# A change to a kernel

A Trainium2 kernel in raw Bass for eight cores. Each change is traced through the code before it is run; then its result is given, and at the end why.

## The inputs

From the reference program:

~~~python
D_MODEL = 1024
BATCH = 1
SEQ = 2048
DEPTH = 1
HEAD_DIM = 64
N_HEADS_A = 8
N_KV_HEADS_A = 2
GROUP_A = N_HEADS_A // N_KV_HEADS_A
N_HEADS_B = 8
WINDOW_A = 128
DILATED_PATTERNS = ((128, 1), (512, 4), (2048, 16))
ROPE_THETA = 500000.0
ROPE_DIM = HEAD_DIM // 4
D_FF = 4 * D_MODEL
BLOCK = 128
EPS = 1e-6
WIDTH_QA = N_HEADS_A * HEAD_DIM
WIDTH_KA = N_KV_HEADS_A * HEAD_DIM
WIDTH_B = N_HEADS_B * HEAD_DIM
MIX_WIDTH = WIDTH_QA + WIDTH_B
PROJ_WIDTH = WIDTH_QA + 2 * WIDTH_KA + 3 * WIDTH_B
SPLITS = (WIDTH_QA,
          WIDTH_QA + WIDTH_KA,
          WIDTH_QA + 2 * WIDTH_KA,
          WIDTH_QA + 2 * WIDTH_KA + WIDTH_B,
          WIDTH_QA + 2 * WIDTH_KA + 2 * WIDTH_B)
kernel_name = "hymba_swa_sink_dilated_hybrid"
_drawn_inputs = setup_inputs
def setup_inputs(seed: int = 0) -> dict:
    key = jax.random.key(seed)
    ks = jax.random.split(key, 14)
    f32 = jnp.float32
    x = jax.random.normal(ks[0], (BATCH, SEQ, D_MODEL), f32)
    offsets = jax.random.randint(ks[1], (BATCH, 1), 0, 4096, dtype=jnp.int32)
    positions = offsets + jnp.arange(SEQ, dtype=jnp.int32)[None, :]
    gain = lambda k, n: 1.0 + 0.1 * jax.random.normal(k, (DEPTH, n), f32)
    return {
        "x": x,
        "positions": positions,
        "attn_norm_gain": gain(ks[2], D_MODEL),
        "w_in": jax.random.normal(ks[3], (DEPTH, D_MODEL, PROJ_WIDTH), f32) * D_MODEL ** -0.5,
        "q_norm_a": gain(ks[4], HEAD_DIM),
        "k_norm_a": gain(ks[5], HEAD_DIM),
        "sinks_a": 0.5 * jax.random.normal(ks[6], (DEPTH, N_HEADS_A), f32),
        "q_norm_b": gain(ks[7], HEAD_DIM),
        "k_norm_b": gain(ks[8], HEAD_DIM),
        "w_out": jax.random.normal(ks[9], (DEPTH, MIX_WIDTH, D_MODEL), f32) * MIX_WIDTH ** -0.5,
        "mlp_norm_gain": gain(ks[10], D_MODEL),
        "w_up": jax.random.normal(ks[11], (DEPTH, D_MODEL, D_FF), f32) * D_MODEL ** -0.5,
        "w_down": jax.random.normal(ks[12], (DEPTH, D_FF, D_MODEL), f32) * D_FF ** -0.5,
    }
def setup_inputs(seed=0):
    import zlib
    import numpy as np
    out = dict(_drawn_inputs(seed))
    spreads = {}
    factors = {'q_norm_a': 5.175, 'k_norm_a': 4.576, 'sinks_a': 64.0, 'q_norm_b': 6.0, 'k_norm_b': 6.687}
    for name, (base, spread) in spreads.items():
        noise = np.random.default_rng([zlib.crc32(name.encode()), seed]).standard_normal(out[name].shape)
        drawn = base * np.exp(spread * noise) if base else spread * noise
        out[name] = __import__('jax').numpy.asarray(drawn.astype(out[name].dtype))
    for name, factor in factors.items():
        out[name] = (out[name] * factor).astype(out[name].dtype)
    return out
~~~

## The kernel

This version passes the check below. Parts that the changes do not touch are left out, as marked.

~~~python
from contextlib import ExitStack
import concourse.bass as bass
from concourse import mybir
P = 128
F32 = mybir.dt.float32
F32R = mybir.dt.float32r
BF16 = mybir.dt.bfloat16
I32 = mybir.dt.int32
ALU = mybir.AluOpType
ACT = mybir.ActivationFunctionType
AX = mybir.AxisListType
HD = 64
# ... lines 13 to 15 left out
EPS = 1e-6
# ... lines 17 to 22 left out
CORES = 8
SPAN, QUERY_SPANS = 128, 4
# ... lines 25 to 31 stand in the diff
TOK = Q_TILES * P
FAR = (5, 6, 7, 8)
KEYS_B = tuple(FAR + (9, 10) + tuple(range(g + 1)) + (2 + g, 3 + g) for g in range(Q_TILES))
KEYS_A = tuple(tuple(range(g + 1)) + (2 + g, 3 + g) for g in range(Q_TILES))
# ... lines 36 to 38 left out
NORMS = 3
DENS = 4
SLOTS = 4
STAGES_1, STAGES_2 = 3, 4
BLOCKS = 4
IN_PIECES = 2 + 4 * UNITS
OUT_PIECES = (HEADS_A + HEADS_B) * HD // P
# ... lines 46 to 52 stand in the diff
OUT_ORDER = tuple(m for first, end in MIX_PARTS for m in range(first, end))
def wait(eng, sem, count):
    if count > 0:
        eng.wait_ge(sem, count)
# ... lines 57 to 65 left out
def keys_of(gi):
    _, group, _, g = item(gi)
    return (KEYS_B if group == "b" else KEYS_A)[g]
def score_pieces(gi):
    _, group, _, g = item(gi)
# ... lines 71 to 73 left out
CHUNKS_A = LOCAL_TILES
CHUNKS_U = Q_TILES + TILES
CHUNKS = CHUNKS_A + CHUNKS_U * UNITS
def chunk(c):
# ... lines 78 to 94 left out
    before = (w if w < IN_PIECES else w - OUT_PIECES) - SLOTS
# ... lines 96 to 99 left out
GROUPS = [("k_a", 0, 0, 3), ("k_a", 0, 3, 2)]
# ... lines 101 to 109 left out
    kind, u, t0, nt = GROUPS[n]
# ... lines 111 to 113 left out
def attention_beats(gis):
# ... lines 115 to 120 left out
    for n, (gi, k) in enumerate(blocks):
        at, last = gis.index(gi), k == len(in_blocks(keys_of(gi))) - 1
# ... lines 123 to 136 left out
    for n, beat in enumerate(beats[ahead:]):
        gaps[first + n * (last - first + 1) // (len(beats) - ahead)] += beat
# ... lines 139 to 173 stand in the diff
            g[15] += turn_group("k_a", 0, 3)
            g[17] += turn_group("q", 0, 0, 1)
# ... lines 176 to 187 left out
        for at, group in norms.items():
# ... lines 189 to 216 left out
    for k, beat in enumerate(beats):
# ... lines 218 to 226 left out
        elif k > scored and len(out[1]) > 1:
            tail.append(out[1].pop(0))
    tail += out[1][:-1] + [("turn_m", 1, 2), ("turn_h", 0, 0), ("turn_h", 0, 1)]
    tail += [out[1][-1], ("h", 1), ("up", 0), ("turn_h", 1, 0), ("turn_h", 1, 1), ("up", 1)]
# ... lines 231 to 237 stand in the diff
    ROW_B = [P * len(KEYS_B[g]) for g in range(Q_TILES)]
    FAR_W = P * len(FAR)
    FIRST, REST = slice(0, D // 2), slice(D // 2, D)
    NEAR_W = [r - FAR_W for r in ROW_B]
    steps = schedule()
    use = turn_uses(steps)
    mlp_pieces = mlp_order(w_up.shape[0])
    with ExitStack() as ctx:
        def sb(name, shape, dt=F32):
            return ctx.enter_context(nc.sbuf_tensor(name, shape, dt))
        def sem(name):
            return ctx.enter_context(nc.semaphore(name))
        def psum(name, shape):
            return ctx.enter_context(nc.psum_tensor(name, shape, F32))
        stage = sb("w_stage", [P, STAGES_1, D])
        mix = sb("mix", [P, Q_TILES, D])
        kT_b = sb("kT_b", [P, 2, TILES * P], F32R)
# ... lines 255 to 260 stand in the diff
        far = sb("far_mask_rows", [P, FAR_W], BF16)
        near = sb("near_mask_rows", [P, sum(NEAR_W)])
        a_rows = sb("a_mask_rows", [P, a_mask.shape[1]], BF16)
        probs = [sb(f"probs{k}", [P, max(ROW_B)]) for k in range(PROBS)]
        pT = sb("probsT", [P, 2, BLOCKS * P])
        raw = h[:].rearrange("p t (s d) -> p (t s) d", d=HD)
# ... lines 267 to 272 stand in the diff
        posf = sb("posf", [P, TILES])
        frq = sb("frq", [P, ROPE_HALF])
# ... lines 275 to 282 stand in the diff
        den = sb("den", [P, DENS])
# ... lines 284 to 294 stand in the diff
        w_landed = [sem(f"w_landed{b}") for b in range(STAGES_1)]
        w_hi_done, w_lo_done = sem("w_hi_done"), sem("w_lo_done")
        x_begun, w_begun = sem("x_begun"), [sem(f"w_begun{w}") for w in range(2)]
# ... lines 298 to 303 stand in the diff
        g_sq_done, g_var_done, g_ln_done, g_root_done = (sem(f"g_{k}_done") for k in ("sq", "var", "ln", "root"))
        g_link, pool_link, qk_ready = sem("g_link"), sem("pool_link"), sem("qk_ready")
        t_done, t_hi_done = sem("t_done"), sem("t_hi_done")
        t_free = [sem(f"t_free{b}") for b in range(2)]
        s_done, s_read = sem("s_done"), sem("s_read")
        sink_in, exp_done = sem("sink_in"), sem("exp_done")
        pv_done, den_done, o_read = sem("pv_done"), sem("den_done"), sem("o_read")
        out_done, own_landed, h_ready, hg_ready = sem("out_done"), sem("own_landed"), sem("h_ready"), sem("hg_ready")
# ... lines 312 to 319 left out
        hi_seq = {s: k for k, s in enumerate(s for s in use if s[0] != "turn_p")}
        p_turns = [s[1:] for s in use if s[0] == "turn_p"]
        p_slot = {s: k % 2 for k, s in enumerate(p_turns)}
        previous_p = {s: p_turns[k - 2] for k, s in enumerate(p_turns) if k >= 2}
# ... lines 324 to 331 stand in the diff
            tu = use[s]
            eng.wait_ge(t_free[tu % 2], tu // 2 + 1)
        def x_tile(j):
            return probs[j % X_RING][:, 0:D]
        def last_turn(gi):
            return use["turn_p", gi, len(in_blocks(keys_of(gi))) - 1]
        def x_batch(t):
            return next(b for b, (first, end) in enumerate(X_BATCHES) if first <= t < end)
# ... lines 340 to 343 left out
        def scaled(w, cols):
            blocks = stage[:, w % STAGES_1, cols].rearrange("p (k n) -> p k n", n=P)
            k0, k1 = cols.start // P, cols.stop // P
# ... lines 347 to 354 left out
        def pairs(n, b):
            kind, _, t0, nt = GROUPS[n]
            return [raw_slot(kind, t0 + t) + 2 * b for t in range(nt)]
        def qk_parts(n, b):
            kind, _, t0, nt = GROUPS[n]
            own = (slice(0, HD), slice(HD, P))
            out = []
            for e in range(2):
                if kind == "q":
                    hi, lo = (qT[:, 2 * b + e, part, :] for part in range(2))
                    out.append((own[e], [hi[own[e], :], hi[own[1 - e], :]], [lo[own[e], :], lo[own[1 - e], :]]))
                else:
                    keys = (kT_b if kind == "k_b" else kT_a)[:, e, t0 * P:(t0 + nt) * P]
                    out.append((own[e], [keys[own[e], :]], [keys[own[1 - e], :]]))
# ... lines 369 to 377 stand in the diff
            return room[:, MIX_TILES[s[1]], first:end, :]
        def split_blocks(s):
            blocks = BLOCKS
# ... lines 381 to 393 left out
        def neg_mask(gi, k):
            _, group, _, g = item(gi)
# ... lines 396 to 403 left out
        @block.sync
# ... lines 405 to 412 stand in the diff
                sp.dma_start(stage[:, w % STAGES_1, :], source(w)).then_inc(w_landed[w % STAGES_1], 16)
            sp.dma_start(pos[:], positions).then_inc(pos_landed, 16)
            sp.dma_start(attn_gains[:], attn_gain).then_inc(gain_landed, 16)
            for cols, x_sem, w_sems in ((FIRST, x_begun, w_begun), (REST, x_landed[0], w_landed)):
                for w in range(2):
                    sp.dma_start(stage[:, w, cols], w_in[w][:, cols]).then_inc(w_sems[w], 16)
                sp.dma_start(x_tile(0)[:, cols], x[0][:, cols]).then_inc(x_sem, 16)
            load_x(1)
# ... lines 421 to 446 stand in the diff
                load_w(w)
        @block.scalar
        def _(act):
            nc.scalar.preload_act_table_set("trig_and_small")
            def rope():
# ... lines 452 to 454 left out
            def tables():
                nc.scalar.preload_act_table_set("natural_log_exp_and_others")
            def begin_piece(w):
                act.wait_ge(begun_scaled, w + 1)
                nc.scalar.activation(place(w)[0][:, FIRST], stage[:, w, FIRST], ACT.Copy).then_inc(w_hi_begun, 1)
            def round_piece(w):
                cols = REST if w < 2 else slice(0, D)
# ... lines 462 to 464 left out
                    act.wait_ge(w_scaled, w + 1)
# ... lines 466 to 477 stand in the diff
                nc.scalar.activation(x_ln[:, cols], x_var[:, cols], ACT.Ln).then_inc(x_ln_done, 1)
                act.wait_ge(x_ln_done, b + 1)
                nc.scalar.activation(x_root[:, cols], x_ln[:, cols], ACT.Exp, scale=-0.5).then_inc(x_root_done, 1)
            def split(*s):
                act.wait_ge(t_done, use[s] + 1)
                nc.scalar.activation(split_target(s, xT_hi), split_blocks(s), ACT.Copy).then_inc(t_hi_done, 1)
            def read_chunk(c):
                kind, u, t = chunk(c)
                act.wait_ge(proj_done, c + 1)
                act.wait_ge(x_inv_done, x_batch(t) + 1)
                width = 4 if kind == "q" else 2
                if kind != "kv_a" and u:
                    n = next(n for n, g in enumerate(GROUPS) if g[0] == ("q" if kind == "q" else "k_b")
                             and g[1] == u - 1 and g[2] <= t < g[2] + g[3])
                    for b in range(2 if kind == "q" else 1):
                        act.wait_ge(t_done, use["turn_qk", n, b] + 1)
                elif kind == "kv_b" and raw_slot("k_b", t) >= RAW_KA:
                    act.wait_ge(t_done, use["turn_qk", GROUP_AT["k_a", 0, 3], 0] + 1)
                first = raw_slot({"q": "q", "kv_b": "k_b", "kv_a": "k_a"}[kind], t)
                nc.scalar.activation(raw[:, first:first + width, :],
                                     proj_ps[:, c % 2, 0:width * HD].rearrange("p (h d) -> p h d", d=HD), ACT.Copy,
                                     scale=x_inv[:, t:t + 1]).then_inc(raw_out, 1)
            def norm_root(n):
# ... lines 501 to 504 left out
                nc.scalar.activation(g_root[:, n % NORMS, 0:heads], g_ln[:, n % NORMS, 0:heads], ACT.Exp,
                                     scale=-0.5).then_inc(g_root_done, 1)
# ... lines 507 to 512 stand in the diff
                ins.then_inc(t_hi_done, 1)
            def exp(gi):
# ... lines 515 to 521 left out
                wait(act, o_read, gi - DENS + 1)
                nc.scalar.activation(row, row, ACT.Exp, scale=-1.0, bias=neg_max[:, gi % PROBS, last:last + 1],
                                     accum_out=den[:, gi % DENS:gi % DENS + 1]).then_inc(exp_done, 1)
            def turn_p(gi, k):
                tu = use["turn_p", gi, k]
                if tu % 2 == 0:
                    blocks = len(in_blocks(keys_of(gi))[k])
                    act.wait_ge(t_done, tu + 1)
# ... lines 530 to 536 stand in the diff
                    does[s[0]](*s[1:])
                elif s in hi_seq:
                    split(*s)
        @block.gpsimd
# ... lines 541 to 546 stand in the diff
                ins.then_inc(pool_link, 1)
                pool.wait_ge(pool_link, links[0])
            def scale_piece(w):
                if w >= IN_PIECES:
                    return
                pool.wait_ge(w_landed[w % STAGES_1], 16 * (w // STAGES_1 + 1))
# ... lines 553 to 558 stand in the diff
                heads = nt * per
                first = raw_slot(kind, t0)
# ... lines 561 to 564 left out
                wait(pool, qk_ready, n)
                var, root, inv, tmp = (t[:, n % NORMS, 0:heads] for t in (g_var, g_root, g_inv, g_tmp))
# ... lines 567 to 586 left out
                link(nc.gpsimd.tensor_tensor(x2s, x2, s_t, ALU.mult))
                nc.gpsimd.tensor_tensor(x1, x1, c_t, ALU.mult)
                link(nc.gpsimd.tensor_tensor(x2, x2, c_t, ALU.mult))
# ... lines 590 to 596 stand in the diff
        @block.vector
        def _(dve):
# ... lines 599 to 603 left out
            def angles(c):
# ... lines 605 to 612 left out
                if c in (2, 3):
                    magic = 1.5 * 2.0 ** 23
                    scale = {2: 4096.0, 3: 1.0}[c]
# ... lines 616 to 619 left out
                if c == 4:
                    rope_step(nc.vector.tensor_scalar(turns[:], ang[:], -1.0, None, ALU.mult))
                    rope_step(nc.vector.tensor_tensor(turns[:], turns[:], ang[:], ALU.max))
                    nc.vector.tensor_scalar(cos[:], turns[:], -1.0, TWO_PI / 4, ALU.mult, ALU.add).then_inc(rope_dve, 1)
# ... lines 624 to 628 left out
            def scale_begun(w):
# ... lines 630 to 632 left out
                nc.vector.tensor_tensor(blocks, blocks, by, ALU.mult).then_inc(begun_scaled, 1)
            def begin_piece(w):
                hi, lo = place(w)
# ... lines 636 to 638 left out
            def split_piece(w):
                hi, lo = place(w)
                cols = REST if w < 2 else slice(0, D)
# ... lines 642 to 652 stand in the diff
                nc.vector.scalar_tensor_tensor(x_inv[:, cols], x_tm2[:, cols], 1.5, root, ALU.add, ALU.mult) \
                    .then_inc(x_inv_done, 1)
            def split(*s):
                dve.wait_ge(t_hi_done, hi_seq[s] + 1)
                nc.vector.tensor_tensor(split_target(s, xT_lo), split_blocks(s), split_target(s, xT_hi).bitcast(F32),
                                        ALU.subtract).then_inc(t_free[use[s] % 2], 1)
            def read_chunk(c):
# ... lines 660 to 663 left out
                dve.wait_ge(x_inv_done, x_batch(t) + 1)
# ... lines 665 to 667 left out
            def constants():
# ... lines 669 to 673 left out
                nc.vector.tensor_scalar(neg_sink[:], neg_sink[:], -1.0, None, ALU.mult).then_inc(consts_ready, 1)
            def norm(n):
                heads = GROUPS[n][3] * (4 if GROUPS[n][0] == "q" else 2)
                ss, var = (t[:, n % NORMS, 0:heads] for t in (g_ss, g_var))
                kind, _, t0, _ = GROUPS[n]
# ... lines 679 to 681 left out
                wait(dve, g_link, n)
                wait(dve, qk_ready, n - NORMS + 1)
                if n == 0:
                    dve.wait_ge(rope_done, 1)
                nc.vector.tensor_tensor(sq[:, 0:heads, :], qk, qk, ALU.mult).then_inc(g_sq_done, 1)
                dve.wait_ge(g_sq_done, n + 1)
                nc.vector.tensor_reduce(ss, sq[:, 0:heads, :], AX.X, ALU.add).then_inc(g_link, 1)
                dve.wait_ge(g_link, n + 1)
                nc.vector.tensor_scalar(var, ss, 1.0 / HD, EPS, ALU.mult, ALU.add).then_inc(g_var_done, 1)
            def turn_qk(n, b):
# ... lines 692 to 696 left out
                ins.then_inc(t_free[use[s] % 2], 1)
            def least(gi, k):
                u, group, e, g = item(gi)
                head = 2 * u + e
                row, best = probs[gi % PROBS], neg_max[:, gi % PROBS, :]
# ... lines 702 to 709 stand in the diff
                    width = P * len(KEYS_A[g])
                    nc.vector.tensor_copy(row[:, width:width + 1], neg_sink[:, head:head + 1]).then_inc(sink_in, 1)
                widths = [w for _, w in pieces_by_run(gi)]
                col, width = sum(widths[:k]), widths[k]
                sp = scores_before[gi] + k
                dve.wait_ge(s_done, sp + 1)
                if k:
                    dve.wait_ge(s_read, sp)
# ... lines 718 to 720 left out
                nc.vector.tensor_tensor_reduce(row[:, col:col + width], s_ps[:, sp % 2, 0:width], neg_mask(gi, k),
                                               1.0, start, ALU.add, ALU.min, best[:, k:k + 1]).then_inc(s_read, 1)
            def turn_p(gi, k):
                tu = use["turn_p", gi, k]
                if tu % 2 == 1:
                    blocks = len(in_blocks(keys_of(gi))[k])
                    dve.wait_ge(t_done, tu + 1)
# ... lines 728 to 730 left out
            def values(gi, k):
# ... lines 732 to 735 left out
                inv = den_inv[:, gi % 2:gi % 2 + 1]
                dve.wait_ge(pv_done, values_seq["values", gi, k] + 1)
                nc.vector.reciprocal(inv, den[:, gi % DENS:gi % DENS + 1]).then_inc(den_done, 1)
# ... lines 739 to 741 left out
            def residual(t):
                dve.wait_ge(own_landed, 16 * (Q_TILES + 1))
                for c in range(D // 512):
                    dve.wait_ge(out_done, D // 512 * t + c + 1)
                    cols = slice(512 * c, 512 * (c + 1))
                    nc.vector.tensor_tensor(h[:, t, cols], acc[t][:, c], h[:, t, cols], ALU.add).then_inc(h_ready, 1)
# ... lines 748 to 754 stand in the diff
                    does[s[0]](*s[1:])
                elif s in hi_seq:
                    split(*s)
        @block.tensor
        def _(pe):
            for _ in range(WARM_UP):
                nc.tensor.transpose(o_ps[:, 0, 0:P], ident[:], ident[:])
            def turn(s, rows, first, blocks):
                tu = use[s]
                wait(pe, t_free[tu % 2], tu // 2)
# ... lines 765 to 776 stand in the diff
                group, u = (("b", last - 1), ("a", last), ("b", last))[part]
                pe.wait_ge(o_read, items(u, group)[3 if part == 0 else 2 * t + 1] + 1)
                turn(("turn_m", t, part), mix[:, t, :], first, end - first)
# ... lines 780 to 782 left out
            def project(c, half):
# ... lines 784 to 787 left out
                elif half == 0 or c == 0:
                    pe.wait_ge(w_lo_done, w + 2)
# ... lines 790 to 797 stand in the diff
                for k in range(half * KT // 2, (half + 1) * KT // 2):
                    nc.tensor.matmul(out, xT_hi[:, t, k, :], hi[:, :, k, :], start=(k == 0), stop=False)
                    nc.tensor.matmul(out, xT_hi[:, t, k, :], lo[:, :, k, :], start=False, stop=False)
# ... lines 801 to 803 left out
            def turn_qk(n, b):
                pe.wait_ge(qk_ready, n + 1)
                tu = use["turn_qk", n, b]
                wait(pe, t_free[tu % 2], tu // 2)
# ... lines 808 to 810 left out
                ins.then_inc(t_done, 1)
            def score(gi, k):
# ... lines 813 to 823 left out
                sp = scores_before[gi] + k
# ... lines 825 to 830 left out
            def turn_p(gi, k):
# ... lines 832 to 846 left out
            def project_out(t, m):
# ... lines 848 to 855 left out
                hi, lo = (r[:, MIX_TILES[t], m, :] for r in (xT_hi, xT_lo))
                wh, wl = place(IN_PIECES + m)
                for c in range(D // 512):
                    cols = slice(512 * c, 512 * (c + 1))
# ... lines 860 to 864 left out
            def first_hidden(f):
                pe.wait_ge(w_lo_done, IN_PIECES + OUT_PIECES + f + 1)
                for b in range(2):
                    freed(pe, ("turn_h", 0, b))
# ... lines 869 to 875 stand in the diff
                if s[0] in does:
                    does[s[0]](*s[1:])
# ... lines 878 to 880 left out
def up_products(nc, out, weights, slot, rows, first_tile, tiles):
    w_hi, w_lo = (t[:, slot, :].rearrange("p (k n) -> p k n", n=P) for t in weights)
    rows_hi, rows_lo = (t[:, first_tile:first_tile + tiles, :, :] for t in rows)
    KT = w_hi.shape[1]
# ... lines 885 to 894 left out
def mlp_phase(nc, w_up, w_down, out, w_hi, w_lo, xT_hi, xT_lo, h, acc, up_ps):
    D = w_down.shape[2]
# ... lines 897 to 900 left out
    with ExitStack() as ctx:
        def sb(name, shape, dt=F32):
            return ctx.enter_context(nc.sbuf_tensor(name, shape, dt))
        def sem(name):
            return ctx.enter_context(nc.semaphore(name))
        stage = sb("w_stage2", [P, STAGES_2, D])
        y = sb("y", [P, Q_TILES, D])
        ss, var, root_sq = (sb(f"h_{k}", [P, Q_TILES]) for k in ("ss", "var", "root_sq"))
        relu = sb("relu", [P, 2, TOK])
        hid = sb("hidden", [P, 2, TOK])
        hid_hi, hid_lo = (sb(f"hidden_{k}", [P, 2, TOK], F32R) for k in ("hi", "lo"))
# ... lines 912 to 960 left out
        def _(dve):
            def split_piece(n):
# ... lines 963 to 984 left out
            for t in range(Q_TILES):
                dve.wait_ge(rows_done, Q_TILES * (F - 1) + t + 1)
                for c in range(OC):
                    cols = slice(512 * c, 512 * (c + 1))
                    nc.vector.scalar_tensor_tensor(y[:, t, cols], acc[t][:, c], root_sq[:, t:t + 1], h[:, t, cols],
                                                   ALU.mult, ALU.add).then_inc(y_ready, 1)
        @block.tensor
        def _(pe):
            for n, (kind, f) in enumerate(order):
                slot = (IN_PIECES + n) % SLOTS
                wait(pe, w_lo_done, n - EARLY_MLP + 1)
                if kind == "up":
                    wait(pe, relu_done, f - 1)
# ... lines 998 to 1001 left out
                else:
                    pe.wait_ge(hid_lo_done, f + 1)
                    hi, lo = hid_hi[:, f % 2, :], hid_lo[:, f % 2, :]
                    for t in range(Q_TILES):
                        tok = hidden_columns(t)
                        for stat, w, begins, ends in ((hi, w_hi, f == 0, False), (hi, w_lo, False, False),
                                                      (lo, w_hi, False, f == F - 1)):
                            for c in range(OC):
# ... lines 1010 to 1016 stand in the diff
        def sb(name, shape, dt=F32):
            return ctx.enter_context(nc.sbuf_tensor(name, shape, dt))
        ident = sb("ident", [P, P])
        w_hi, w_lo = sb("w_hi", [P, SLOTS, D], F32R), sb("w_lo", [P, SLOTS, D], F32R)
        xT_hi, xT_lo = sb("xT_hi", [P, TILES, D // P, P], F32R), sb("xT_lo", [P, TILES, D // P, P], F32R)
        h = sb("own_rows", [P, Q_TILES, D])
        proj_ps = ctx.enter_context(nc.psum_tensor("proj_ps", [P, 2, 512], F32))
        s_ps = ctx.enter_context(nc.psum_tensor("s_ps", [P, 2, 512], F32))
        up_ps = ctx.enter_context(nc.psum_tensor("up_ps", [P, 2, 512], F32))
        with ExitStack() as first:
            cleared = first.enter_context(nc.semaphore("cleared"))
            block = first.enter_context(nc.Block())
            @block.gpsimd
            def _(pool):
                nc.gpsimd.memset(ident[:], 0.0).then_inc(cleared, 1)
# ... lines 1032 to 1038 stand in the diff
def core_times(core):
    start, residues = SPAN * QUERY_SPANS * (core // 2), core % 2
    times = []
    for spans in TILE_SPANS:
        for span, own in spans:
# ... lines 1044 to 1066 left out
def kernel(x, positions, attn_norm_gain, w_in, q_norm_a, k_norm_a, sinks_a, q_norm_b, k_norm_b, w_out,
# ... lines 1068 to 1072 left out
    x, positions = np.asarray(x), np.asarray(positions)
    batch, seq, d_model = x.shape
    kt = d_model // P
# ... lines 1076 to 1097 left out
    for core in range(CORES):
        times = core_times(core)
        inside = np.asarray(times) >= 0
        x_core = np.zeros((len(times), d_model), x.dtype)
        pos_core = np.zeros(len(times), positions.dtype)
        x_core[inside] = x[0][np.asarray(times)[inside]]
# ... lines 1104 to 1110 stand in the diff
            "near_mask_in": near,
# ... lines 1112 to 1118 stand in the diff
    nc = bacc.Bacc("TRN2", target_bir_lowering=False, num_devices=CORES, dynamic_dma_scratch_size=1024)
    args = [nc.dram_tensor(name, a.shape, mb.dt.from_np(a.dtype), kind="ExternalInput").ap()
# ... lines 1121 to 1125 left out
    for core in range(CORES):
        layer[rows[core]] = results.results[core]["layer_out"]
    return layer.reshape(batch, seq, d_model)
~~~

## The check

Each version is built for the chip and then run in the instruction-level simulator with its race detector on. The run must end, and the outputs must be finite and agree with the reference within bounds. A version can fail by a data race, a semaphore race, a deadlock, NaN or inf, wrong values, a read of memory that it has not written, or a refusal by the build. The simulator fills memory that was never written with NaN and refuses most reads of bytes that still belong to an earlier tile. The race detector takes semaphore waits and drains, with what follows from them, as order. Queue order serves between TensorE's matmuls and transposes, except in the row-tile case below; on another engine it does not order a compute instruction's write after an earlier compute instruction's read, whatever the distance. It also counts as data races, when nothing orders them, two engines on one PSUM bank and 32-partition quadrant, reads included; two matmuls from different row tiles of one tiling mode into one bank and quadrant; and two Pool instructions in which different Q7 cores both read or both write the same 16 partitions, the cores being counted from each operand's start partition. A wait on an engine's compute instruction covers its earlier compute instructions. Most reads of SBUF or PSUM bytes last written under another tensor's name are refused, padding included.

## Change 1, to the kernel above

~~~diff
--- before.py
+++ after.py
@@ -25,7 +25,7 @@
 Q_TILES = 2
 TILES = 11
 LOCAL_TILES = 5
-WARM_UP = 30
+WARM_UP = 60
 TILE_SPANS = (((12, True), (13, True)), ((14, True), (15, True)), ((11, False), (11, True)),
               ((13, False), (12, False)), ((14, False), (15, False))) + tuple(
                   ((2 * t, True), (2 * t + 1, True)) for t in range(6))
@@ -46,7 +46,7 @@
 EARLY_MLP = 4
 PIECES_1 = IN_PIECES + OUT_PIECES + EARLY_MLP
 X_RING = 3
-X_BATCHES = ((0, 2), (2, 4), (4, 6), (6, 9), (9, TILES))
+X_BATCHES = ((0, 1), (1, 3), (3, 5), (5, 8), (8, TILES))
 MIX_TILES = (8, 9)
 ROW_TILES = (10, 9)
 MIX_PARTS = ((4, 7), (0, 4), (7, 8))
@@ -139,35 +139,30 @@
 def turn_group(kind, u, t0, b=0):
     return [("turn_qk", GROUP_AT[kind, u, t0], b)]
 def schedule():
-    def turn_x(j):
-        return [("turn_x", j, 0), ("turn_x", j, 1)]
-    steps = [("weigh", w) for w in range(6)] + [("tables",)]
-    steps += [("scale", 0), ("scale", 1), ("begin", 0), ("begin", 1)] + turn_x(0) + [("chunk", 0, 0)]
-    steps += [("piece", 0), ("piece", 1), ("squares", 0)] + turn_x(1) + [("chunk", 0, 1), ("squares", 1)]
-    steps += turn_x(2) + [("squares", 2), ("x_inv", 0), ("read", 0)]
-    for c in range(1, CHUNKS_A):
-        steps += [("chunk", c, 0)] + turn_x(c + 2)
-        if c in (2, 3):
-            steps += [("piece", c), ("chunk", c, 1), ("read", c), ("squares", c + 2)]
-        else:
-            steps += [("squares", c + 2), ("chunk", c, 1), ("read", c)]
-        if c in (1, 3):
-            steps.append(("x_inv", (c + 1) // 2))
-        steps.append(("angles", c))
-        if c == 4:
-            steps.append(("constants",))
+    def take_x(j):
+        return [("x_split", j, 1), ("squares", j), ("sum", j)]
+    steps = [("weigh", 0), ("weigh", 1), ("tables",), ("scale", 0), ("scale", 1), ("begin", 0), ("begin", 1)]
+    steps += [("x_split", 0, 0), ("chunk", 0, 0), ("piece", 0), ("piece", 1)] + take_x(0) + [("chunk", 0, 1)]
+    steps += take_x(1) + [("ss", 0), ("x_inv", 0), ("read", 0)]
+    steps += [("chunk", 1, 0)] + take_x(2) + [("angles", 1), ("chunk", 1, 1), ("ss", 1), ("ss", 2), ("weigh", 2)]
+    steps += [("x_inv", 1), ("chunk", 2, 0), ("read", 1)] + take_x(3) + [("angles", 2), ("piece", 2), ("chunk", 2, 1)]
+    steps += [("read", 2), ("weigh", 3), ("chunk", 3, 0)] + take_x(4) + [("angles", 3), ("piece", 3), ("chunk", 3, 1)]
+    steps += [("ss", 3), ("ss", 4), ("x_inv", 2), ("weigh", 4), ("chunk", 4, 0), ("read", 3), ("angles", 4), ("weigh", 5)]
+    steps += [("chunk", 4, 1), ("read", 4)]
     halves = 2 * CHUNKS_U
     gaps = [[[] for _ in range(halves)] for _ in range(UNITS)]
     for u in range(UNITS):
         g = gaps[u]
         norms = {9 if u == 0 else 6: ("q", u, 0), 13: ("k_b", u, 0), 21: ("k_b", u, 4)}
         if u == 0:
-            for k in range(4):
-                g[2 * k + 1] += turn_x(7 + k) + [("squares", 7 + k)]
+            for k in range(TILES - CHUNKS_A):
+                g[2 * k + 3] += take_x(CHUNKS_A + k)
+                g[2 * k + 6].append(("ss", CHUNKS_A + k))
             g[0].append(("piece", 4))
+            g[1].append(("constants",))
             g[2] += [("piece", 5), ("rope",), ("tables",)]
-            g[4].append(("x_inv", 3))
-            g[8].append(("x_inv", 4))
+            g[11].append(("x_inv", 3))
+            g[17].append(("x_inv", 4))
             g[11] += [("weigh", 6), ("weigh", 7)]
             norms |= {5: ("k_a", 0, 0), 7: ("k_a", 0, 3)}
             g[12] += turn_group("k_a", 0, 0)
@@ -231,7 +226,7 @@
     return steps + tail
 def turn_uses(steps):
     return {s: n for n, s in enumerate(s for s in steps if s[0].startswith("turn_"))}
-def split_phase(nc, x, positions, attn_gain, w_in, w_out, mlp_gain, w_up, w_down, head_gains, sinks, far_mask,
+def split_phase(nc, x, own, positions, attn_gain, w_in, w_out, mlp_gain, w_up, w_down, head_gains, sinks, far_mask,
                 near_mask, a_mask, ident, w_hi, w_lo, xT_hi, xT_lo, h, proj_ps, s_ps, up_ps):
     D = x.shape[2]
     KT = D // P
@@ -255,6 +250,8 @@
         with nc.sbuf_tensor("mlp_gain_row", [P, D], F32) as room:
             mlp_gain_row = room[:]
         kT_a = sb("kT_a", [P, KV_A, LOCAL_TILES * P], F32R)
+        with nc.sbuf_tensor("x_squares", [P, 2, D], F32) as room:
+            x_sq = room[:]
         qT = sb("qT", [P, 4, 2, TOK], F32R)
         v_b = sb("v_b", [P, 2, TILES, P])
         v_a = sb("v_a", [P, LOCAL_TILES, P])
@@ -267,6 +264,8 @@
         sq = sb("squares", [P, 8, HD])
         last_out = slice(HEADS_A * HD + 2 * (UNITS - 1) * HD, HEADS_A * HD + 2 * UNITS * HD)
         rot = [mix[:, t, last_out] for t in range(Q_TILES)]
+        x_sums = sb("x_sums", [P, 2, P])
+        ones = sb("ones", [P, 1])
         cos = sb("cos", [P, TILES, ROPE_HALF])
         sin = sb("sin", [P, TILES, ROPE_HALF])
         pos = sb("pos", [P, TILES], I32)
@@ -275,8 +274,8 @@
         attn_gains = sb("attn_gains", [P, KT])
         gains = sb("head_gain_rows", [P, 4, HD])
         neg_sink = sb("neg_sink", [P, HEADS_A])
-        x_ss, x_var, x_ln, x_root, x_inv, x_tmp, x_tm2 = (
-            sb(f"x_{k}", [P, TILES]) for k in ("ss", "var", "ln", "root", "inv", "tmp", "tm2"))
+        x_var, x_ln, x_root, x_inv, x_tmp, x_tm2 = (
+            sb(f"x_{k}", [P, TILES]) for k in ("var", "ln", "root", "inv", "tmp", "tm2"))
         g_ss, g_var, g_ln, g_root, g_inv, g_tmp = (sb(f"g_{k}", [P, NORMS, 8]) for k in
                                                    ("ss", "var", "ln", "root", "inv", "tmp"))
         neg_max = sb("neg_max", [P, PROBS, 3])
@@ -284,11 +283,11 @@
         den_inv = sb("den_inv", [P, 2])
         turns = sq[:].rearrange("p h d -> p (h d)")[:, 0:TILES * ROPE_HALF].rearrange("p (t d) -> p t d", d=ROPE_HALF)
         masks_raw = v_b[:, 0, :, :].rearrange("p t n -> p (t n)")[:, 0:FAR_W + a_mask.shape[1]]
-        junk = pT[:].rearrange("p b n -> p (b n)")
         hg = (v_b[:, 0, 0:KT, :].rearrange("p t n -> p (t n)"), probs[0][:, 0:D])
         acc = (proj_ps, s_ps)
         t_ps = psum("t_ps", [P, 2, BLOCKS, P])
         o_ps = up_ps
+        ss_ps = up_ps[:, 1, 0:TILES]
         pos_landed, freqs_set, gain_landed, const_landed = sem("pos_landed"), sem("freqs_set"), sem("gain_landed"), sem("const_landed")
         rope_link, rope_dve, rope_done = sem("rope_link"), sem("rope_dve"), sem("rope_done")
         consts_ready = sem("consts_ready")
@@ -298,6 +297,8 @@
         begun_scaled, w_scaled = sem("begun_scaled"), sem("w_scaled")
         w_hi_begun, w_lo_begun = sem("w_hi_begun"), sem("w_lo_begun")
         x_landed = [sem(f"x_landed{b}") for b in range(X_RING)]
+        x_hi_begun, x_lo_begun, x_hi_done, x_lo_done = (sem(f"x_{k}") for k in ("hi_begun", "lo_begun", "hi_done", "lo_done"))
+        x_sq_done, x_sum_done, ones_set = sem("x_sq_done"), sem("x_sum_done"), sem("ones_set")
         x_sumsq, x_var_done, x_ln_done, x_root_done = (sem(f"x_{k}_done") for k in ("sumsq", "var", "ln", "root"))
         x_link, x_inv_done = sem("x_link"), sem("x_inv_done")
         proj_done, raw_out, v_out = sem("proj_done"), sem("raw_out"), sem("v_out")
@@ -324,8 +325,6 @@
         def pT_free(eng, gi, k):
             if (gi, k) in previous_p:
                 eng.wait_ge(pv_done, values_seq[("values",) + previous_p[gi, k]] + 1)
-            else:
-                eng.wait_ge(x_sumsq, TILES)
         def kv_chunks(c):
             return sum(chunk(k)[0] != "q" for k in range(c))
         def freed(eng, s):
@@ -369,9 +368,11 @@
             return out
         def qk_rows(s, rows):
             return t_ps[rows, use[s] % 2, 0:len(pairs(*s[1:])), :].rearrange("p t q -> p (t q)")
+        def x_part(j, part):
+            k0 = KT // 2 * part if j == 0 else 0
+            k1 = KT // 2 * (part + 1) if j == 0 else KT
+            return x_tile(j)[:, k0 * P:k1 * P].rearrange("p (k n) -> p k n", n=P), xT_hi[:, j, k0:k1, :], xT_lo[:, j, k0:k1, :]
         def split_target(s, room):
-            if s[0] == "turn_x":
-                return room[:, s[1], 4 * s[2]:4 * s[2] + 4, :]
             if s[0] == "turn_h":
                 return room[:, ROW_TILES[s[1]], 4 * s[2]:4 * s[2] + 4, :]
             first, end = MIX_PARTS[s[2]]
@@ -405,8 +406,8 @@
         def _(sp):
             def load_x(j):
                 if j >= X_RING:
-                    sp.wait_ge(x_sumsq, j - X_RING + 1)
-                    sp.wait_ge(t_done, use["turn_x", j - X_RING, 1] + 1)
+                    sp.wait_ge(x_sq_done, j - X_RING + 1)
+                    sp.wait_ge(x_lo_done, j - X_RING + 1)
                 sp.dma_start(x_tile(j), x[j]).then_inc(x_landed[j % X_RING], 16)
             def load_w(w):
                 wait(sp, w_lo_done, w - STAGES_1 + 1)
@@ -421,26 +422,23 @@
             load_x(2)
             load_w(2)
             load_x(3)
+            load_w(3)
             load_x(4)
-            load_x(5)
-            load_w(3)
             for g, row in enumerate(head_gains):
                 sp.dma_start(gains[:, g, :], row.to_broadcast([P, HD])).then_inc(const_landed, 16)
             sp.dma_start(neg_sink[:], sinks.to_broadcast([P, HEADS_A])).then_inc(const_landed, 16)
             sp.dma_start(masks_raw[:, 0:FAR_W], far_mask).then_inc(const_landed, 16)
             sp.dma_start(masks_raw[:, FAR_W:], a_mask).then_inc(const_landed, 16)
-            load_x(6)
             load_w(4)
-            load_x(7)
             load_w(5)
-            for j in range(8, TILES):
+            for j in range(CHUNKS_A, TILES):
                 load_x(j)
             sp.dma_start(near[:], near_mask).then_inc(const_landed, 16)
             for w in range(6, PIECES_1):
                 if w == PIECES_1 - 2:
                     sp.wait_ge(t_done, use["turn_qk", GROUP_AT["k_b", UNITS - 1, 8], 0] + 1)
                     for t in range(Q_TILES):
-                        sp.dma_start(h[:, t, :], x[t]).then_inc(own_landed, 16)
+                        sp.dma_start(h[:, t, :], own[t]).then_inc(own_landed, 16)
                     last = items(UNITS - 1, "a")[-1]
                     sp.wait_ge(s_done, scores_before[last] + len(score_pieces(last)))
                     sp.dma_start(mlp_gain_row, mlp_gain.to_broadcast([P, D])).then_inc(own_landed, 16)
@@ -466,12 +464,16 @@
                 else:
                     act.wait_ge(w_landed[w % STAGES_1], 16 * (w // STAGES_1 + 1))
                 nc.scalar.activation(place(w)[0][:, cols], stage[:, w % STAGES_1, cols], ACT.Copy).then_inc(w_hi_done, 1)
-            def sum_squares(j):
-                act.wait_ge(x_landed[j % X_RING], 16 * (j // X_RING + 1))
-                if j == 0:
+            def x_split(j, part):
+                at, hi, _ = x_part(j, part)
+                if part == 0:
                     act.wait_ge(x_begun, 16)
-                wait(act, x_sumsq, j)
-                nc.scalar.activation(junk, x_tile(j), ACT.Square, accum_out=x_ss[:, j:j + 1]).then_inc(x_sumsq, 1)
+                else:
+                    act.wait_ge(x_landed[j % X_RING], 16 * (j // X_RING + 1))
+                nc.scalar.activation(hi, at, ACT.Copy).then_inc(x_hi_done if part else x_hi_begun, 1)
+            def squares(j):
+                wait(act, x_sum_done, j - 1)
+                nc.scalar.activation(x_sq[:, j % 2, :], x_tile(j), ACT.Square).then_inc(x_sq_done, 1)
             def x_root_of(b):
                 cols = slice(*X_BATCHES[b])
                 act.wait_ge(x_var_done, b + 1)
@@ -507,6 +509,8 @@
             def turn_qk(n, b):
                 s = ("turn_qk", n, b)
                 act.wait_ge(t_done, use[s] + 1)
+                if GROUPS[n][:2] == ("q", 0):
+                    act.wait_ge(x_sum_done, TILES)
                 for rows, rounded, _ in qk_parts(n, b):
                     for out in rounded:
                         ins = nc.scalar.activation(out, qk_rows(s, rows), ACT.Copy)
@@ -530,7 +534,7 @@
                     pT_free(act, gi, k)
                     nc.scalar.activation(pT[:, p_slot[gi, k], 0:blocks * P], t_ps[:, 0, 0:blocks, :].rearrange("p t q -> p (t q)"),
                                          ACT.Copy).then_inc(t_free[0], 1)
-            does = {"begin": begin_piece, "piece": round_piece, "squares": sum_squares, "x_inv": x_root_of, "rope": rope, "tables": tables, "read": read_chunk,
+            does = {"begin": begin_piece, "piece": round_piece, "x_split": x_split, "squares": squares, "x_inv": x_root_of, "rope": rope, "tables": tables, "read": read_chunk,
                     "norm_root": norm_root, "turn_qk": turn_qk, "exp": exp, "turn_p": turn_p}
             for s in steps:
                 if s[0] in does:
@@ -541,6 +545,7 @@
         def _(pool):
             for k in range(ROPE_HALF):
                 nc.gpsimd.memset(frq[:, k:k + 1], ROPE_THETA ** (-k / ROPE_HALF)).then_inc(freqs_set, 1)
+            nc.gpsimd.memset(ones[:], 1.0).then_inc(ones_set, 1)
             links = [0]
             def link(ins):
                 links[0] += 1
@@ -553,6 +558,15 @@
                 pool.wait_ge(gain_landed, 16)
                 blocks, by = scaled(w, REST if w < 2 else slice(0, D))
                 nc.gpsimd.tensor_tensor(blocks, blocks, by, ALU.mult).then_inc(w_scaled, 1)
+            def sum_squares(j):
+                if j >= CHUNKS_A:
+                    return
+                sq = x_sq[:, j % 2, :]
+                pool.wait_ge(x_sq_done, j + 1)
+                link(nc.gpsimd.tensor_tensor(sq[:, 0:4 * P], sq[:, 0:4 * P], sq[:, 4 * P:8 * P], ALU.add))
+                link(nc.gpsimd.tensor_tensor(sq[:, 0:2 * P], sq[:, 0:2 * P], sq[:, 2 * P:4 * P], ALU.add))
+                wait(pool, x_sumsq, j - 1)
+                nc.gpsimd.tensor_tensor(x_sums[:, j % 2, :], sq[:, 0:P], sq[:, P:2 * P], ALU.add).then_inc(x_sum_done, 1)
             def norm(n):
                 kind, _, t0, nt = GROUPS[n]
                 per = 4 if kind == "q" else 2
@@ -590,7 +604,7 @@
                 nc.gpsimd.tensor_tensor(x1, x1, x2s, ALU.subtract)
                 ins = nc.gpsimd.tensor_tensor(x2, x2, x1s, ALU.add)
                 ins.then_inc(qk_ready, 1)
-            does = {"weigh": scale_piece, "norm_root": norm}
+            does = {"weigh": scale_piece, "sum": sum_squares, "norm_root": norm}
             for s in steps:
                 if s[0] in does:
                     does[s[0]](*s[1:])
@@ -642,11 +656,23 @@
                 dve.wait_ge(w_hi_done, w + 1)
                 nc.vector.tensor_tensor(lo[:, cols], stage[:, w % STAGES_1, cols], hi[:, cols].bitcast(F32), ALU.subtract) \
                     .then_inc(w_lo_done, 1)
+            def x_split(j, part):
+                at, hi, lo = x_part(j, part)
+                dve.wait_ge(x_hi_done if part else x_hi_begun, j + 1)
+                nc.vector.tensor_tensor(lo, at, hi.bitcast(F32), ALU.subtract).then_inc(x_lo_done if part else x_lo_begun, 1)
+            def sum_squares(j):
+                if j < CHUNKS_A:
+                    return
+                dve.wait_ge(x_sq_done, j + 1)
+                dve.wait_ge(x_sum_done, j)
+                dve.wait_ge(x_sumsq, j - 1)
+                nc.vector.tensor_reduce(x_sums[:, j % 2, :], x_sq[:, j % 2, :].rearrange("p (k n) -> p n k", n=P), AX.X,
+                                        ALU.add).then_inc(x_sum_done, 1)
             def x_inverse(b):
                 cols = slice(*X_BATCHES[b])
                 var, root = x_var[:, cols], x_root[:, cols]
                 dve.wait_ge(x_sumsq, X_BATCHES[b][1])
-                nc.vector.tensor_scalar(var, x_ss[:, cols], 1.0 / D, EPS, ALU.mult, ALU.add).then_inc(x_var_done, 1)
+                nc.vector.tensor_scalar(var, ss_ps[:, cols], 1.0 / D, EPS, ALU.mult, ALU.add).then_inc(x_var_done, 1)
                 dve.wait_ge(x_root_done, b + 1)
                 x_step(nc.vector.tensor_tensor(x_tmp[:, cols], root, root, ALU.mult))
                 x_step(nc.vector.scalar_tensor_tensor(x_tm2[:, cols], x_tmp[:, cols], -0.5, var, ALU.mult, ALU.mult))
@@ -702,8 +728,8 @@
                 if gi == 0:
                     dve.wait_ge(const_landed, 16 * 8)
                     dve.wait_ge(consts_ready, 1)
-                    dve.wait_ge(x_sumsq, TILES)
-                    dve.wait_ge(t_done, use["turn_x", TILES - 1, 1] + 1)
+                    dve.wait_ge(x_sq_done, TILES)
+                    dve.wait_ge(x_lo_done, TILES)
                 if k == 0 and gi >= PROBS:
                     dve.wait_ge(t_done, last_turn(gi - PROBS) + 1)
                 if group == "a":
@@ -748,7 +774,7 @@
                     dve.wait_ge(h_ready, D // 512 * t + c + 1)
                     nc.vector.tensor_tensor(hg[t][:, cols], h[:, t, cols], mlp_gain_row[:, cols], ALU.mult) \
                         .then_inc(hg_ready, 1)
-            does = {"angles": angles, "scale": scale_begun, "begin": begin_piece, "piece": split_piece, "x_inv": x_inverse, "read": read_chunk, "constants": constants, "norm": norm,
+            does = {"angles": angles, "x_split": x_split, "sum": sum_squares, "scale": scale_begun, "begin": begin_piece, "piece": split_piece, "x_inv": x_inverse, "read": read_chunk, "constants": constants, "norm": norm,
                     "turn_qk": turn_qk, "score": least, "turn_p": turn_p, "values": values, "h": residual}
             for s in steps:
                 if s[0] in does:
@@ -765,12 +791,11 @@
                 for k in range(blocks):
                     ins = nc.tensor.transpose(t_ps[:, tu % 2, k, :], rows[:, (first + k) * P:(first + k + 1) * P], ident[:])
                 ins.then_inc(t_done, 1)
-            def turn_x(j, b):
-                if j == 0 and b == 0:
-                    pe.wait_ge(x_begun, 16)
-                else:
-                    pe.wait_ge(x_landed[j % X_RING], 16 * (j // X_RING + 1))
-                turn(("turn_x", j, b), x_tile(j), BLOCKS * b, BLOCKS)
+            def sum_of_squares(j):
+                pe.wait_ge(x_sum_done, j + 1)
+                pe.wait_ge(ones_set, 1)
+                wait(pe, x_var_done, x_batch(j))
+                nc.tensor.matmul(ss_ps[:, j:j + 1], x_sums[:, j % 2, :], ones[:], start=True, stop=True).then_inc(x_sumsq, 1)
             def turn_m(t, part):
                 first, end = MIX_PARTS[part]
                 last = UNITS - 1
@@ -790,8 +815,10 @@
                 if half == 0:
                     wait(pe, raw_out, c - 1)
                     wait(pe, v_out, kv_chunks(c - 1))
-                if kind == "kv_a" or (kind == "kv_b" and u == 0 and t >= CHUNKS_A):
-                    freed(pe, ("turn_x", t, half))
+                if c == 0 and half == 0:
+                    pe.wait_ge(x_lo_begun, 1)
+                elif kind == "kv_a" or (kind == "kv_b" and u == 0 and t >= CHUNKS_A):
+                    pe.wait_ge(x_lo_done, t + 1)
                 out = proj_ps[:, c % 2, 0:2 * P]
                 slot = w % SLOTS
                 hi, lo = (t_[:, slot:slot + 2, :].rearrange("p s (k n) -> p s k n", n=P) for t_ in (w_hi, w_lo))
@@ -869,7 +896,7 @@
                 pe.wait_ge(o_read, n_items)
                 up_products(nc, up_ps[:, f % 2, hidden_columns(0)], (w_hi, w_lo), ring_slot(IN_PIECES + OUT_PIECES + f),
                             (xT_hi, xT_lo), ROW_TILES[0], 1)
-            does = {"turn_x": turn_x, "chunk": project, "turn_qk": turn_qk, "score": score, "turn_p": turn_p,
+            does = {"ss": sum_of_squares, "chunk": project, "turn_qk": turn_qk, "score": score, "turn_p": turn_p,
                     "values": values, "turn_m": turn_m, "out": project_out, "turn_h": turn_h,
                     "up": first_hidden}
             for s in steps:
@@ -1010,7 +1037,7 @@
                                 ins = nc.tensor.matmul(acc[t][:, c], stat[:, tok], w[:, slot, 512 * c:512 * (c + 1)],
                                                        start=begins, stop=ends)
                         ins.then_inc(rows_done, 1)
-def hybrid_decoder_layer(nc, x, positions, attn_gain, w_in, q_gain_b, q_gain_a, k_gain_b, k_gain_a, sinks,
+def hybrid_decoder_layer(nc, x, own, positions, attn_gain, w_in, q_gain_b, q_gain_a, k_gain_b, k_gain_a, sinks,
                          far_mask, near_mask, a_mask, w_out, mlp_gain, w_up, w_down, out):
     D = x.shape[2]
     with ExitStack() as ctx:
@@ -1032,7 +1059,7 @@
                 pool.wait_ge(cleared, 1)
                 pool.affine_select(out=ident[:], in_=ident[:], compare_op=ALU.not_equal, fill=1.0, base=0,
                                    pattern=[[-1, P]], channel_multiplier=1)
-        split_phase(nc, x, positions, attn_gain, w_in, w_out, mlp_gain, w_up, w_down,
+        split_phase(nc, x, own, positions, attn_gain, w_in, w_out, mlp_gain, w_up, w_down,
                     (q_gain_b, q_gain_a, k_gain_b, k_gain_a), sinks, far_mask, near_mask, a_mask, ident, w_hi, w_lo,
                     xT_hi, xT_lo, h, proj_ps, s_ps, up_ps)
         mlp_phase(nc, w_up, w_down, out, w_hi, w_lo, xT_hi, xT_lo, h, (proj_ps, s_ps), up_ps)
@@ -1104,7 +1131,8 @@
         pos_core[inside] = positions[0][np.asarray(times)[inside]]
         far, near, a = neg_masks(times)
         in_maps.append({
-            "x_in": x_core.reshape(TILES, P, d_model),
+            "x_in": x_core.reshape(TILES, P, kt, P).transpose(0, 3, 2, 1).reshape(TILES, P, d_model),
+            "own_in": x_core[:TOK].reshape(Q_TILES, P, d_model),
             "positions_in": pos_core.reshape(TILES, P).T,
             **shared,
             "far_mask_in": far,
@@ -1112,7 +1140,7 @@
             "a_mask_in": a,
         })
         rows.append(times[:TOK])
-    names = ("x_in", "positions_in", "attn_gain_in", "w_in_in", "q_gain_b_in", "q_gain_a_in", "k_gain_b_in",
+    names = ("x_in", "own_in", "positions_in", "attn_gain_in", "w_in_in", "q_gain_b_in", "q_gain_a_in", "k_gain_b_in",
              "k_gain_a_in", "sinks_in", "far_mask_in", "near_mask_in", "a_mask_in", "w_out_in", "mlp_gain_in", "w_up_in",
              "w_down_in")
     in_maps = [{name: np.ascontiguousarray(m[name]) for name in names} for m in in_maps]
~~~

### Trace

**Step 1. The hunks in order.**
- `WARM_UP` goes from 30 to 60 (`o_ps` bank 0). `X_BATCHES` is recut to (0,1), (1,3), (3,5), (5,8), (8,11).
- `schedule()` loses `turn_x` and gains `x_split`, `sum`, `ss`. `constants` moves to `g[1]`, `x_inv` 3 and 4 to `g[11]` and `g[17]`.
- `x_squares` is opened and closed just before `qT`. `x_sums` and `ones` are new; `x_ss` and `junk` go.
- `ss_ps` is `up_ps[:, 1, 0:TILES]`. New semaphores: `x_hi_*`, `x_lo_*`, `x_sq_done`, `x_sum_done`, `ones_set`. `pT_free` loses its else branch.
- SP has new waits and a new load order. ACT, Pool, DVE and PE get new step bodies. `own` is a new input, and `x_in` arrives transposed on the host.

**Step 2. Layout.** The host forms `reshape(TILES, P, kt, P).transpose(0, 3, 2, 1)`, so partition p, column 128k+n holds x[token n, feature 128k+p]. `xT_hi[:, j, k, :]` needs exactly that, and `x_part` slices it that way. For j=0, part 0 gives k 0..3, columns 0:512, the same as `FIRST`. The residual now reads `own`, token rows of tiles 0 and 1. The names list and the signature both read x, own, positions.

**Step 3. Sum of squares.** Pool folds 1024 to 512 to 256 columns, then adds 0:128 and 128:256. The DVE form reduces k through `"p (k n) -> p n k"`. The matmul has `x_sums[:, j % 2, :]` stationary [128,128] and `ones` moving [128,1]; lhsT.T @ rhs sums partitions and puts token n on partition n. That is what `x_inv[:, t:t + 1]` needs. Both operands are fp32 in SBUF, the output is fp32 in PSUM, and PE waits `ones_set`.

**Step 4. Loading x.** ACT waits `x_begun` for (0,0) and `x_landed` otherwise. DVE waits `x_hi_done` j+1, so the landing reaches it through ACT. `load_x(3)` overwrites `probs[0]` after `x_sq_done` 1 and `x_lo_done` 1, covering ACT's two reads and DVE's. `load_x(10)` waits 8 and 8. PE waits `x_lo_done` t+1, or `x_lo_begun` for chunk 0 half 0. The first `least` waits both counts at 11 before writing `probs`.

**Step 5. Can `x_sq` be overwritten early?** `squares(2)` waits `x_sum_done` 1, `squares(6)` waits 5, `squares(10)` waits 9: always the sum two tiles back. Pool's in-place adds are separated by `link`, which waits `pool_link`. The third add reads after the second link's wait. Pool's next write to slot 0 follows `x_sq_done` 3, itself behind `x_sum_done` 1, so no bare queue order is relied on.

**Step 6. Two engines increment `x_sum_done`: a semaphore race?** Pool makes 1..5. DVE for j=5 has `dve.wait_ge(x_sum_done, j)`, value 5, before its own increment, and later ones follow in turn. Each value has one source. `x_sums` reuse waits `x_sumsq` j-1: 1 for j=2, 4 for j=5, 9 for j=10, so the matmul of j-2 has read the slot.

**Step 7. Bank 1 of `up_ps`.** DVE reads it in `x_inverse` while PE writes columns of it. DVE waits `x_sumsq` to the end of the batch. PE's first matmul of the next batch waits `x_var_done` `x_batch(j)`: ss(1) waits 1, ss(3) waits 2, ss(5) waits 3, ss(8) waits 4. Reads and writes alternate. `start=True` clears bits over the bank, not data (the Trainium skill, PSUM page), so finished columns stay. Warm-up transposes are in bank 0.

**Step 8. The same bank becomes `o_ps`.** Could `values` overtake the read of batch 4? `x_inv` 4 is appended to `g[17]` before `turn_group("q", 0, 0, 1)` there. A-head scores look to need that turn, and `values` follows `exp`, which follows DVE's `least`, later in DVE order than `x_inv` 4. The placement of attention beats is left out; the visible turns put them after 17.

**Step 9. Does the prologue deadlock?** Pool: sum(3) needs ss(1), which stands after chunk (1,1) and before take_x(3). Sum(4) needs ss(2), also there. DVE's `x_inv` 1 needs ss(2), which needs sum(2), before it. SP: `load_w(3)` needs piece 0, `load_x(4)` needs take_x(1), `load_w(5)` needs piece 2, whose own inputs w2 and x3 were issued before. `weigh 5` is after them. Chunk (2,0) stands before read 1, but needs only `raw_out` 1; chunk (3,0) needs 2, given by read 1.

**Step 10. Do the gaps deadlock?** take_x is at `g[3,5,...,13]`, ss at `g[6,8,...,16]`. Sum(7) at 7 needs ss(5) at 6; sum(10) at 13 needs ss(8) at 12; ss(8) needs `x_inv` 3 at 11. The norm places (q at 6 or 9, k_b at 13) imply q chunks first, so kv_b tile 5 is halves 14 and 15 and its read follows `x_inv` 3; tile 8 is halves 20 and 21, after 17.

**Step 11. `qT` on the bytes of `x_squares`.** Both are 8192 B: 2·1024·4 and 4·2·256·4. ACT waits `x_sum_done` 11 before a turn of group ("q", 0); the last sum is at `g[13]` and the visible q turn at `g[17]`. DVE's lo write presumably follows ACT's through `t_hi_done`; its lines are left out. `x_sq` is not read afterwards.

**Step 12. Removed things.** Twenty-two `turn_x` steps go, an even number, so bank parity of the rest stays; `use` and `hi_seq` are recomputed. `pT` has no junk writer, so its first use needs no wait. `constants` in `g[1]` precedes the first kv_b read (halves 4 and 5) over `masks_raw`. The near mask is issued after `load_x(10)`, behind DVE's `x_lo_done` 8 at `g[7]`, hence after the `constants` wait; that wait's value is left out.

**Step 13. Space.** Outer tensors: 512+32768+90112+8192 = 131584. Phase: 12288+8192+11264+5120+8192+11264+2560+1024+5632+1792 = 67328. `probs` with `PROBS` 3 (the value is left out): 15360. `pT` 4096, `sq` 2048, `gains` 1024, `x_sums` 1024. Small: cos and sin 704, pos and posf 88, frq 32, attn_gains 32, neg_sink 32, x_* 264, g_* 576, neg_max 36, den 16, den_inv 8, ones 4 = 1792. Total 224256 of 229376-1024 = 228352. With 4 rows the old version (about 1 KB less) would already be over, so 3 stands, with about 4 KB left.

**Step 14. Weighing.** No fault stands. The riskiest new access is DVE's read of `ss_ps` beside PE's matmuls in one bank; `wait(pe, x_var_done, x_batch(j))` closes it. What remains is in left-out lines: a stray use of `turn_x`, or an early beat. The forecast is that the version will pass.

Verdict before the run: it passes the check (chance of passing: 85 in 100).

### Result

The version passed the check. It also gave the right result on a Trainium2 chip.

## Why change 1 passed

A near version failed with a data race:

~~~text
PsumBankConflict: PSUM bank conflict (core 0): PE WRITE(up_ps) and the earlier DVE READ(up_ps) both use PSUM bank 5, partitions 0-31, and nothing orders them: the earlier instruction is DVE instruction #10 and engine PE is only synchronized with DVE instructions through #9.
Prior Instruction I-1469 : DVE TensorScalarPtr wait:S[x_sumsq_done]>=1 out=[dt.float32@x_var_set:[[11, 128], [1, 1]]] in=[dt.float32@up_ps_set+512:[[1024, 128], [1, 1]], 0.0009765625, 0.000001] op0=AluOpType.mult reverse0=False op1=AluOpType.add reverse1=False apply_transpose=False is_tensor_scalar_addr=False is_scalar_tensor_tensor=False is_tensor_tensor_scan=False negate_second_output=False  update:S[x_var_done]++1
[cut]
~~~

From that version to this one:

~~~diff
--- before.py
+++ after.py
@@ -795,4 +795,5 @@
                 pe.wait_ge(x_sum_done, j + 1)
                 pe.wait_ge(ones_set, 1)
+                wait(pe, x_var_done, x_batch(j))
                 nc.tensor.matmul(ss_ps[:, j:j + 1], x_sums[:, j % 2, :], ones[:], start=True, stop=True).then_inc(x_sumsq, 1)
             def turn_m(t, part):
~~~

The place most easily broken is PSUM bank 5, the second bank of `up_ps`. PE writes a column of `ss_ps` there for every tile, and DVE's `x_inverse` reads earlier columns with `tensor_scalar(var, ss_ps[:, cols], ...)`. The columns are disjoint. By the check's rule and the PSUM page, two engines on one bank and quadrant still conflict.

DVE is ordered after PE by `dve.wait_ge(x_sumsq, X_BATCHES[b][1])`. The return order at the first batch edge comes only from `wait(pe, x_var_done, x_batch(j))`, the one line by which the near version differs. At the second edge another wait gives it too: chunk 3 waits `x_lo_done` 4, and DVE's `x_split` 3 stands after `x_inv` 1. Its message shows a DVE read of `up_ps_set+512` after `x_sumsq_done>=1`, batch 0 of `((0, 1), (1, 3), ...)`. It names a PE write to bank 5 ordered only after DVE #9, while the read is #10. The PE write is likely `ss` 1, the first after that batch.

With the line, `ss` 1 and 2 wait for 1, `ss` 3 and 4 for 2, `ss` 5 to 7 for 3, and `ss` 8 to 10 for 4. No cycle arises, because the schedule places each `x_inv` before the next batch's first `ss`: `x_inv` 3 is at `g[11]`, `ss` 8 at `g[12]`. `start=True` clears only the written-bits of the bank, so finished sums remain readable.

The trace in hindsight. The forecast was right. Step 7 decided it: it found both directions of order on bank 1 of `up_ps`, and step 14 named the same line that the near version lacks.

Step 4 is false in "covering ACT's two reads": tile 0 has three ACT reads, `x_split` parts 0 and 1 and `squares`. The waits cover all three.

Steps 8, 10, 11, 12 and 13 rested partly on left-out lines: the place of the attention beats, the chunk order, the lo write of `qT`, the wait in `constants`, and `PROBS`. The pass settles for the simulator that the program builds, ends and shows no race there. The chip run shows a right result, though it does not by itself prove each ordering.

To carry over. When a change has one engine read finished columns of a PSUM bank while TensorE keeps writing other columns of it, check for a wait in both directions at every batch edge, and that the schedule puts each read before the write that waits for it.
